# A change to a kernel

A Trainium2 kernel in raw Bass. Each change is traced through the code before it is run; then its result is given, and at the end why.

## The inputs

From the reference program:

~~~python
D_MODEL = 2048
BATCH = 1
SEQ = 512
DEPTH = 1
CTX_LEN = 256
GRID_W = 64
ROPE_BASE = 10000.0
EPS = 1e-6
NEG = -1e30
BLOCK = 128
MLA_HEADS = 8
MLA_NOPE = 128
MLA_ROPE = 64
MLA_V = 128
MLA_Q_RANK = 512
MLA_KV_RANK = 512
MLA_WIDTH = MLA_HEADS * MLA_V
SWA_HEADS = 16
SWA_KV_HEADS = 4
SWA_GROUP = SWA_HEADS // SWA_KV_HEADS
SWA_HEAD_DIM = 64
SWA_WIDTH = SWA_HEADS * SWA_HEAD_DIM
SWA_KV_WIDTH = SWA_KV_HEADS * SWA_HEAD_DIM
WINDOW = 128
IN_SPLITS = (MLA_Q_RANK, MLA_KV_RANK, MLA_ROPE, MLA_WIDTH,
             SWA_WIDTH, SWA_KV_WIDTH, SWA_KV_WIDTH, SWA_WIDTH,
             D_MODEL, D_MODEL)
IN_WIDTH = 512 + 512 + 64 + 1024 + 1024 + 256 + 256 + 1024 + 2 * D_MODEL
kernel_name = "hybrid_mla_swa_sink_gated_dit_block"
_drawn_inputs = setup_inputs
def setup_inputs(seed: int = 0) -> dict:
    key = jax.random.key(seed)
    ks = jax.random.split(key, 20)
    D = D_MODEL
    def nrm(k, shape, fan_in):
        return jax.random.normal(k, shape, jnp.float32) * (fan_in ** -0.5)
    return {
        "x": jax.random.normal(ks[0], (BATCH, SEQ, D), jnp.float32),
        "c": jax.random.normal(ks[1], (BATCH, D), jnp.float32),
        "ctx": jax.random.normal(ks[2], (BATCH, CTX_LEN, D), jnp.float32),
        "c_ctx": jax.random.normal(ks[3], (D,), jnp.float32),
        "w_ada": nrm(ks[4], (DEPTH, D, 3 * D), D),
        "b_ada": 0.02 * jax.random.normal(ks[5], (DEPTH, 3 * D), jnp.float32),
        "norm_g": 1.0 + 0.02 * jax.random.normal(ks[6], (DEPTH, D), jnp.float32),
        "w_in": nrm(ks[7], (DEPTH, D, IN_WIDTH), D),
        "b_in": 0.02 * jax.random.normal(ks[8], (DEPTH, IN_WIDTH), jnp.float32),
        "q_norm_g": 1.0 + 0.02 * jax.random.normal(ks[9], (DEPTH, MLA_Q_RANK), jnp.float32),
        "kv_norm_g": 1.0 + 0.02 * jax.random.normal(ks[10], (DEPTH, MLA_KV_RANK), jnp.float32),
        "w_uq": nrm(ks[11], (DEPTH, MLA_Q_RANK, MLA_HEADS * (MLA_NOPE + MLA_ROPE)), MLA_Q_RANK),
        "w_ukv": nrm(ks[12], (DEPTH, MLA_KV_RANK, MLA_HEADS * (MLA_NOPE + MLA_V)), MLA_KV_RANK),
        "sink": jax.random.normal(ks[13], (DEPTH, SWA_HEADS), jnp.float32),
        "w_branch_a": nrm(ks[14], (DEPTH, MLA_WIDTH, D), MLA_WIDTH),
        "w_branch_b": nrm(ks[15], (DEPTH, SWA_WIDTH, D), SWA_WIDTH),
        "w_out": nrm(ks[16], (DEPTH, D, D), D),
        "final_g": 1.0 + 0.02 * jax.random.normal(ks[17], (D,), jnp.float32),
    }
def setup_inputs(seed=0):
    import zlib
    import numpy as np
    out = dict(_drawn_inputs(seed))
    spreads = {}
    factors = {'b_ada': 5.177,
     'norm_g': 8.0,
     'b_in': 7.587,
     'q_norm_g': 8.0,
     'kv_norm_g': 8.0,
     'sink': 8.0,
     'final_g': 2.826}
    for name, (base, spread) in spreads.items():
        noise = np.random.default_rng([zlib.crc32(name.encode()), seed]).standard_normal(out[name].shape)
        drawn = base * np.exp(spread * noise) if base else spread * noise
        out[name] = __import__('jax').numpy.asarray(drawn.astype(out[name].dtype))
    for name, factor in factors.items():
        out[name] = (out[name] * factor).astype(out[name].dtype)
    return out
~~~

## The kernel

This version passes the check below. Parts that the changes do not touch are left out, as marked.

~~~python
import concourse.bass as bass
from concourse import mybir
from contextlib import ExitStack
F32 = mybir.dt.float32
F32R = mybir.dt.float32r
ALU = mybir.AluOpType
ACT = mybir.ActivationFunctionType
AX = mybir.AxisListType
P = 128
D = 2048
SEQ, CTX = 512, 256
TOK = SEQ + CTX
# ... lines 13 to 17 left out
MLA_HEADS, NOPE, ROPE = 8, 128, 64
MLA_SCALE = float(NOPE + ROPE) ** -0.5
SWA_HEADS, KV_GROUPS, HD = 16, 4, 64
GROUP = SWA_HEADS // KV_GROUPS
SWA_SCALE = float(HD) ** -0.5
QB = SEQ // P
# ... lines 24 to 33 left out
U_MLA = U_SWA + KV_GROUPS * 8 - 4
U_MG = U_MLA + MLA_HEADS * 4
U_OUT = U_MG + KT * 6
U_END = U_OUT + 32
B_SWA, B_MLA, B_MG = 13, 13 + 16, 13 + 16 + 8
B_END = B_MG + 32
# ... lines 40 to 57 left out
def build(nc, xT_d, x_d, cT_d, gate_w_d, pair_d, b_adaT_d, b_gate_d, norm_gT_d, stream_d, biasT_d, qn_gT_d, kvn_gT_d,
          sink_d, final_g_d, cos_d, sin_d, rot_d, ident_d, masks_d, out_d):
    es = ExitStack()
    with es:
        base = (nc.sbuf_base + 63) // 64 * 64
        KB = 1024
        def at(name, off_kb, shape, dt=F32):
            return nc.alloc_sbuf_tensor_at(name, shape, dt, offset=base + int(off_kb * KB))
# ... lines 66 to 74 left out
        cos = at("cos", 96, [P, SEQ])
        sin = at("sin", 98, [P, SEQ])
# ... lines 77 to 82 left out
        D0 = 105
        bias = small[:, 0:B_END]
# ... lines 85 to 118 left out
        kpe_lo = at("kpe_lo", D0 + 23, [P, TOK], F32R)
        ks_f = at("ks_f", D0 + 26, [P, 2, TOK])
        vT_f = at("vT_f", D0 + 32, [P, 2, TOK])
        kraw = at("kraw", D0 + 38, [P, 2, TOK])
        krot = at("krot", D0 + 44, [P, SEQ])
        nsq_kv = at("nsq_kv", D0 + 46, [P, RT, TOK])
        nsq_q = at("nsq_q", D0 + 58, [P, RT, SEQ])
        nrstd = at("nrstd", D0 + 46, [P, 2, TOK])
        q_st = at("q_st", D0 + 38, [P, GROUP, SEQ], F32R)
        k_hi2 = at("k_hi2", D0 + 46, [P, TOK], F32R)
        k_lo2 = at("k_lo2", D0 + 49, [P, TOK], F32R)
        v_st = at("v_st", D0 + 52, [P, QB + CB, P], F32R)
# ... lines 131 to 137 stand in the diff
        qf2 = at("qf2", D0 + 94.25, [P, 2, SEQ])
        gate_e = at("gate_e", D0 + 80.25, [P, SEQ])
        qt = at("qt", D0 + 98.25, [P, SEQ])
        o_low = at("o_low", D0 + 100.25, [64, SEQ])
        qn_hi = at("qn_hi", D0 + 0, [P, SEQ], F32R)
        qn_lo = at("qn_lo", D0 + 2, [P, SEQ], F32R)
        qr_st = at("qr_st", D0 + 4, [P, SEQ], F32R)
        kn_hi = at("kn_hi", D0 + 6, [P, TOK], F32R)
        kn_lo = at("kn_lo", D0 + 9, [P, TOK], F32R)
        v_hi = at("v_hi", D0 + 12, [P, QB + CB, P], F32R)
        v_lo = at("v_lo", D0 + 15, [P, QB + CB, P], F32R)
        qrf = at("qrf", D0 + 18, [64, SEQ])
# ... lines 150 to 155 left out
        prob = at("prob", D0 + 96, [P, 2, TOK])
        a_gate = at("a_gate", D0 + 90, [P, SEQ])
# ... lines 158 to 176 left out
        ps = es.enter_context(nc.psum_tensor("ps", [P, 8, 512], F32))
# ... lines 178 to 182 left out
        w_hi_done, w_lo_done, w_used = sems("w_hi_done w_lo_done w_used")
# ... lines 184 to 193 left out
        swa_q_out, swa_q_rotated, swa_q_step, swa_q_mixed, swa_q_hi, swa_q_lo = sems("swa_q_out swa_q_rotated swa_q_step swa_q_mixed swa_q_hi swa_q_lo")
# ... lines 195 to 197 left out
        swa_gate_z, swa_gate_exp, swa_gate_step, swa_gated, swa_gated_hi, swa_gated_lo, swa_spilled = sems(
            "swa_gate_z swa_gate_exp swa_gate_step swa_gated swa_gated_hi swa_gated_lo swa_spilled")
        mla_v_proj, mla_qr_proj = sem("mla_v_proj"), sem("mla_qr_proj")
        mla_qk_hi, mla_qk_lo, mla_qr_out, mla_q_rotated, mla_q_step, mla_q_mixed, mla_qr_hi, mla_qr_lo = sems(
            "mla_qk_hi mla_qk_lo mla_qr_out mla_q_rotated mla_q_step mla_q_mixed mla_qr_hi mla_qr_lo")
# ... lines 203 to 205 left out
        mla_gate_z, mla_gate_exp, mla_gate_step, mla_free, mla_gated_hi, mla_gated_lo, mla_spilled = sems(
            "mla_gate_z mla_gate_exp mla_gate_step mla_free mla_gated_hi mla_gated_lo mla_spilled")
# ... lines 208 to 223 left out
        def _(sp):
# ... lines 225 to 227 left out
            consts = [(pair, pair_d), (b_ada, b_adaT_d), (norm_g, norm_gT_d), (bias, biasT_d), (qn_g, qn_gT_d),
                      (kvn_g, kvn_gT_d), (sink, sink_d), (ident[:, :], ident_d), (rot[:, :], rot_d),
                      (masks_f[:, :, :], masks_d), (cos[:, :], cos_d), (sin[:, :], sin_d)]
            for dst, src in consts:
                sp.dma_start(dst, src).then_inc(const_in, 16)
            def load(u, s):
                sp.wait_ge(w_lo_done, u - (RAWS - 1))
                sp.dma_start(raw[:, s, :], (stream_d[u] if isinstance(u, int) else stream_d[bass.ds(u, 1)].rearrange("u p n -> (u p) n"))).then_inc(raw_full[s], 16)
# ... lines 236 to 250 left out
            for g in range(KV_GROUPS):
# ... lines 252 to 258 left out
            with sp.Fori(0, MLA_HEADS - 1) as h:
                head_loads(h, range(4))
                spill(spill_a[bass.ds(h, 1)], a_stage[:, :, :], mla_gated_hi, mla_gated_lo, h + 1, mla_spilled)
            head_loads(MLA_HEADS - 1, range(3))
            sp.wait_ge(swa_spilled, 9 * 16)
            sp.wait_ge(w_used, U_MG - 2)
# ... lines 265 to 270 left out
            def merge_loads(r):
                for j in range(4):
                    for i in range(6):
                        if i < 4:
                            n = r * 16 + (4 * j + i)
                            sp.wait_ge(g_lo_done, n + 1)
                            sp.dma_start(g_w[:, :], gate_w_d[n] if isinstance(n, int) else
                                         gate_w_d[bass.ds(n, 1)].rearrange("u p n -> (u p) n")).then_inc(gate_w_in, 16)
# ... lines 279 to 286 left out
                sp.dma_start(spill_gate[r] if isinstance(r, int) else spill_gate[bass.ds(r, 1)].rearrange("c v n -> (c v) n"),
# ... lines 288 to 291 left out
            sp.wait_ge(w_used, U_OUT - 1)
# ... lines 293 to 296 left out
            sp.wait_ge(w_used, U_OUT)
# ... lines 298 to 308 left out
        def _(g):
            def split_lo(u, s, w):
                g.wait_ge(w_hi_done, u + 1)
                g.tensor_tensor(w_lo[:, w, :], raw[:, s, :], w_hi[:, w, :].bitcast(F32), ALU.subtract).then_inc(w_lo_done, 1)
            g.wait_ge(x_rstd, 1)
            for i in range(4):
                for k in range(4 * i, 4 * i + 4):
                    g.tensor_tensor(xT[:, k, :], xT[:, k, :], rstd[:, :], ALU.mult).then_inc(x_normed, 1)
                g.wait_ge(scale_made, i + 1)
                for k in range(4 * i, 4 * i + 4):
                    g.wait_ge(x_normed, k + 1)
                    for v, c in ((0, slice(0, SEQ)), (1, slice(SEQ, TOK))):
                        ins = g.tensor_scalar(xT[:, k, c], xT[:, k, c], scale1[:, k, v:v + 1], shift[:, k, v:v + 1], ALU.mult, ALU.add)
                    ins.then_inc(h_made, 1)
            g.wait_ge(w_lo_done, U_Z)
# ... lines 324 to 329 left out
        def _(pe):
            mm = nc.tensor.matmul
            PASS = ((w_hi, 0), (w_hi, 1), (w_lo, 0))
            def ada_unit(u, a, bank):
                pe.wait_ge(w_lo_done, u + 1)
# ... lines 335 to 338 left out
                ins.then_inc(w_used, 1)
# ... lines 340 to 346 left out
            def proj(w, kts, lat, ctx, k0=0, parts=None):
                for k in kts:
                    kk = k - k0
                    for n, (wt, lo) in enumerate(PASS):
                        wk = (parts[wt is w_lo] if parts else wt[:, w, :])[:, kk * P:kk * P + P]
                        st, sp_ = k == 0 and n == 0, k == KT - 1 and n == 2
                        ins = mm(lat, wk, (h_lo if lo else h_hi)[:, k, :], start=st, stop=sp_)
                        if ctx is not None:
                            ins = mm(ctx, wk, (hc_lo if lo else hc_hi)[:, k, :], start=st, stop=sp_)
                return ins
            def proj_tile(u, par, lat, ctx):
                for half in range(2):
                    pe.wait_ge(w_lo_done, u + half + 1)
                    proj((par + half) % WS, range(half * 8, half * 8 + 8), lat, ctx, half * 8).then_inc(w_used, 1)
            pe.wait_ge(silu_ready, 1)
            for n in range(CHUNKS):
# ... lines 363 to 379 left out
                if i >= 0:
                    u = early_unit(i)
                    pe.wait_ge(w_lo_done, u + 1)
                    if i == EARLY - 1:
                        pe.wait_ge(ada_row_ready, CHUNKS - 1)
                    for k in range(8):
# ... lines 386 to 389 left out
                        ins = proj(0, [k], *z_out(i), 0, w_parts(u))
                    ins.then_inc(w_used, 1)
            for t in range(EARLY):
                pe.wait_ge(w_lo_done, U_S + t + 1)
                for k in range(8, KT):
                    if t == 0:
                        pe.wait_ge(h_ready, k + 1)
                    ins = proj(t % WS, [k], *z_out(t), 8)
                ins.then_inc(w_used, 1)
# ... lines 399 to 442 left out
            def swa_scores(g, s):
# ... lines 444 to 449 left out
                elif s == 0:
                    pe.wait_ge(swa_q_lo, g * 4 + 2)
# ... lines 452 to 454 left out
                if s == 3 * GROUP:
                    pe.wait_ge(swa_q_lo, g * 4 + 4)
# ... lines 457 to 467 left out
            def swa_filler(g, s):
                shares = 2 if g < KV_GROUPS - 1 else 4
                f, part = s // shares, s % shares
                u = U_SWA + 8 * g + f
                if part == 0:
                    pe.wait_ge(w_lo_done, u + 1)
                    if f in (2, 4) and g < KV_GROUPS - 1:
# ... lines 475 to 479 left out
                ks = range((f % 2) * 8 + part * (8 // shares), (f % 2) * 8 + (part + 1) * (8 // shares))
                ins = proj(u % WS, ks, ps[:, 7, :], None, (f % 2) * 8)
                if part == shares - 1:
                    ins.then_inc(w_used, 1)
# ... lines 484 to 502 left out
            for g in range(KV_GROUPS):
                last = g == KV_GROUPS - 1
                for s in range(16):
# ... lines 506 to 508 left out
                    if s in ROTATE and not last:
# ... lines 510 to 513 left out
                    if s % GROUP == 0 and g + s:
                        blk = g * QB + s // GROUP - 1
                        if blk % QB in (1, 2) and not last:
# ... lines 517 to 519 left out
                    if s == 15 and not last:
                        swa_scores(g + 1, 0)
            swa_values(KV_GROUPS - 1, QB - 1)
# ... lines 523 to 539 left out
            def mla_transpose(h, s):
                tb = two_banks(4)
                pe.wait_ge(mla_prob, h * QB + (s + 1))
                if s >= 1:
                    pe.wait_ge(mla_pT_lo, h * QB + s)
                for k in range(QB + CB):
                    ins = nc.tensor.transpose(tb[:, k * P:k * P + P], prob[:, s % 2, k * P:k * P + P], ident[:, :])
                ins.then_inc(mla_pT, 1)
            lat, cx = slice(0, SEQ), slice(SEQ, TOK)
            pe.wait_ge(n_lo, RT)
            pe.wait_ge(swa_gate_z, 8)
            with pe.Fori(0, MLA_HEADS) as h:
                u0 = U_MLA
                def kv_proj(c0, b):
                    return mla_proj(0, 0, [
                        (ps[:, b, :], c0, lambda k: ckv_hi[:, k, lat], lambda k: ckv_lo[:, k, lat]),
# ... lines 556 to 566 stand in the diff
                    for p, (vv, pt) in enumerate(((v_hi, pt_hi), (v_lo, pt_hi), (v_hi, pt_lo))):
                        if p != 1:
                            pe.wait_ge(mla_pT_lo if p else mla_pT_hi, h * QB + (2 * half + 2))
                        for k in range(QB + CB):
                            ins = mm(ps[:, 6, cols], vv[:, k, :], pt[:, k, cols], start=p == 0 and k == 0,
                                     stop=p == 2 and k == QB + CB - 1)
                    return ins
                pe.wait_ge(w_lo_done, h * 4 + (u0 + 1))
                kv_proj(P, 2).then_inc(mla_v_proj, 1)
                kv_proj(0, 0).then_inc(w_used, 1)
                pe.wait_ge(mla_v_out, h + 1)
                for k in range(QB + CB):
                    ins = nc.tensor.transpose(two_banks(4)[:, k * P:k * P + P], prob[:, 0, k * P:k * P + P], ident[:, :])
                ins.then_inc(mla_v_T, 1)
                pe.wait_ge(mla_free, h + 1)
                pe.wait_ge(swa_out_free, 17)
                pe.wait_ge(n_lo, 2 * RT)
                pe.wait_ge(w_lo_done, h * 4 + (u0 + 2))
                q_proj(P, 6).then_inc(mla_qr_proj, 1)
                pe.wait_ge(mla_v_lo, h + 1)
# ... lines 587 to 602 stand in the diff
                pe.wait_ge(gate_row_ready, r + 1)
                for j in range(4):
                    u0 = U_MG + 6 * j
                    b0 = 4 * (j % 2)
                    def gate_tile(i):
                        k = 4 * j + i
                        pe.wait_ge(g_lo_done, r * 16 + (k + 2))
                        mm(ps[0:2, 6, :], silu_r[:, k, 0:2], g_hi[:, :], start=k == 0, stop=False)
                        mm(ps[0:2, 6, :], silu_r[:, k, 0:2], g_lo[:, :], start=False, stop=k == KT - 1).then_inc(g_used, 1)
                    pe.wait_ge(mg_free, r * 4 + (j + 1))
                    for i in range(4):
                        pe.wait_ge(w_lo_done, r * 24 + (u0 + i + 1))
                        proj(i % 2, range(i % 2 * 8, i % 2 * 8 + 8), ps[:, b0 + i // 2, :], None, i % 2 * 8).then_inc(w_used, 1)
                        gate_tile(i)
                    pe.wait_ge(mg_free, r * 4 + (j + 2))
                    for i, x in enumerate((B, A)):
                        pe.wait_ge((b_in, a_in)[i], (32, 8 * 16)[i])
                        pe.wait_ge(w_lo_done, r * 24 + (u0 + 4 + i + 1))
# ... lines 621 to 624 left out
                        ins.then_inc(w_used, 1)
# ... lines 626 to 629 left out
            with pe.Fori(0, 2) as r:
                for par in range(2):
                    if par:
                        pe.wait_ge(gate_ready, 4)
                    for c in range(8):
                        pe.wait_ge(w_lo_done, U_OUT + par * 8 + c + 1 + r * 16)
# ... lines 636 to 648 left out
                        ins.then_inc(w_used, 1)
        @block.scalar
        def _(act):
            def split_hi(c, off=0, per=0):
                if per == 0:
                    act.wait_ge(raw_full[c % RAWS], (c // RAWS + 1) * 16)
                    if w_slot(c)[1] > 0:
                        act.wait_ge(w_used, w_slot(c)[1])
                    act.copy(w_parts(c)[0], raw[:, c % RAWS, :]).then_inc(w_hi_done, 1)
                else:
                    act.wait_ge(raw_full[c % RAWS], (off * (per // RAWS) + (c // RAWS + 1)) * 16)
                    act.wait_ge(w_used, off * per + (c - 1))
                    act.copy(w_hi[:, c % WS, :], raw[:, c % RAWS, :]).then_inc(w_hi_done, 1)
            def biased(dst, src, b):
                return act.activation(dst, src, ACT.Identity, bias=b)
            act.wait_ge(c_in, 16)
            act.activation(silu_e, cT, ACT.Exp, scale=-1.0).then_inc(silu_exp, 1)
            split_hi(0)
# ... lines 667 to 669 left out
            def row_out(n):
                act.wait_ge(w_used, chunk_unit(n) + 8)
# ... lines 672 to 679 left out
            for u in range(1, U_S + 1):
                split_hi(u)
# ... lines 682 to 689 left out
                if u == U_ROOT:
                    act.wait_ge(sq_added, KT)
                    act.wait_ge(const_made, 1)
                    act.activation(rstd[:, 0:SEQ], ps[:, 6, :], ACT.Sqrt, scale=1.0 / D, bias=eps_c)
                    act.activation(rstd[:, SEQ:TOK], ps[:, 7, 0:CTX], ACT.Sqrt, scale=1.0 / D, bias=eps_c).then_inc(x_root, 1)
# ... lines 695 to 701 left out
            split_hi(U_S + 1)
            h_hi_of(14)
            h_hi_of(15)
            def z_tile_out(t, used):
                lat, ctx = z_out(t)
                i = t // 2
                act.wait_ge(w_used, used)
                if t % 2:
                    biased(cq[:, i, :], lat, bias[:, t:t + 1]).then_inc(z_bank_free, 1)
                else:
                    biased(ckv[:, i, 0:SEQ], lat, bias[:, t:t + 1]).then_inc(z_bank_free, 1)
                    biased(ckv[:, i, SEQ:TOK], ctx, bias[:, t:t + 1]).then_inc(z_bank_free, 1)
            act.wait_ge(h_ready, KT)
            for t in range(EARLY):
                split_hi(U_S + t + 2)
                z_tile_out(t, U_S + t + 1)
            for t in range(EARLY, 8):
                u = U_Z + 2 * (t - EARLY)
                split_hi(u + 2)
                z_tile_out(t, u + 2)
                split_hi(u + 3)
            def rank_roots():
                act.wait_ge(n_sum, 1)
                for row, cols, src in ((0, slice(0, SEQ), ps[:, 5, :]), (0, slice(SEQ, TOK), ps[:, 6, 0:CTX]), (1, slice(0, SEQ), ps[:, 7, :])):
                    act.activation(nrstd[:, row, cols], src, ACT.Sqrt, scale=1.0 / RANK, bias=eps_c).then_inc(n_root, 1)
            for t in range(5):
                u = U_REST + 2 * t
                split_hi(u + 2)
                act.wait_ge(w_used, u + 2)
# ... lines 731 to 734 left out
                biased(kraw[:, t % 2, 0:SEQ], ps[:, t % 2, :], bias[:, 8 + t:9 + t])
                biased(kraw[:, t % 2, SEQ:TOK], ps[:, 2 + t % 2, 0:CTX], bias[:, 8 + t:9 + t]).then_inc(z_rest_out, 1)
                split_hi(u + 3)
# ... lines 738 to 746 left out
            split_hi(U_Q + 2)
            act.wait_ge(w_used, U_Q + 2)
            biased(qf2[:, 0, :], ps[:, 7, :], bias[:, B_SWA:B_SWA + 1]).then_inc(swa_q_out, 1)
            act.wait_ge(v_T_ready, 2)
            act.copy(vT_f[:, 1, :], two_banks(5)[:, 0:TOK]).then_inc(v_T_out, 1)
            split_hi(U_Q + 3)
            split_hi(U_Q + 4)
            act.wait_ge(w_used, U_Q + 4)
            biased(qf2[:, 1, :], ps[:, 4, :], bias[:, B_SWA + 1:B_SWA + 2]).then_inc(swa_q_out, 1)
            split_hi(U_Q + 5)
            act.wait_ge(n_scaled, 2 * RT)
            def swa_softmax(g, s):
# ... lines 759 to 762 left out
                    act.wait_ge(swa_pT, n - 1)
                act.activation(sprob[:, s % 2, 0:wn], two_banks(2 * (s % 2))[:, 769 - wn:769], ACT.Exp,
                               bias=neg_max[:, s % 2:s % 2 + 1], scale=SWA_SCALE,
                               accum_out=row_sum[:, s % 2:s % 2 + 1]).then_inc(swa_exp, 1)
            def swa_keys(g, part):
                kr = ks_f[64 * (g % 2):64 * (g % 2) + 64, g // 2, K_PARTS[part]]
                act.copy(k_hi2[0:64, K_PARTS[part]], kr)
                act.copy(k_hi2[64:P, K_PARTS[part]], kr).then_inc(swa_k_hi, 1)
            def swa_queries(g, part, j):
                n, c = 4 * g + 2 * part + j, Q_PARTS[part]
                act.wait_ge(swa_q_mixed, 2 * g + j + 1)
                act.copy(q_st[0:64, 2 * j, c], qf2[0:64, j, c])
# ... lines 775 to 782 stand in the diff
                act.copy(o_low[:, :], ps[64:P, 6, :]).then_inc(swa_out_low, 1)
            def swa_values_hi(g):
# ... lines 785 to 798 stand in the diff
                act.wait_ge(swa_spilled, (2 * g + j + 1) * 16)
                act.copy(s_stage[:, 0, :], b_T[:, j, :]).then_inc(swa_gated_hi, 1)
            for part in (0, 1):
                swa_keys(0, part)
            for j in range(2):
                swa_queries(0, 0, j)
            swa_softmax(0, 0)
            swa_keys(0, 2)
            for j in range(2):
                swa_queries(0, 1, j)
            swa_values_hi(0)
            for g in range(KV_GROUPS):
                last = g == KV_GROUPS - 1
                shares = 4 if last else 2
                for s in range(16):
# ... lines 814 to 817 left out
                    elif not last:
                        swa_keys(g + 1, 1)
                    if s % shares == shares - 1:
                        split_hi(U_SWA + 8 * g + s // shares + 2)
                        if s in (3, 7) and not last:
                            j = s // 4
                            act.wait_ge(w_used, U_SWA + 8 * g + 2 * j + 2)
                            if j == 0:
                                act.wait_ge(swa_q_lo, 4 * g + 4)
                            c = B_SWA + 4 * (g + 1) + j
                            biased(qf2[:, j, :], ps[:, 7, :], bias[:, c:c + 1]).then_inc(swa_q_out, 1)
# ... lines 829 to 834 left out
                    if s == 15 and not last:
# ... lines 836 to 839 left out
                    if s in (13, 14) and not last:
# ... lines 841 to 847 left out
                    if last and 4 <= s < 4 + RT:
                        act.wait_ge(swa_v_lo, KV_GROUPS)
                        act.wait_ge(swa_k_lo, 3 * KV_GROUPS)
                        act.copy(ckv_hi[:, s - 4, :], ckv[:, s - 4, :]).then_inc(n_hi, 1)
                    if s == (7 if last else 11):
# ... lines 853 to 855 left out
            swa_out_low_of(KV_GROUPS * QB - 1)
            for k in range(RT):
                act.copy(cq_hi[:, k, :], cq[:, k, :]).then_inc(n_hi, 1)
            swa_gated_hi_of(3, 0)
            swa_gated_hi_of(3, 1)
            act.wait_ge(n_lo, 2 * RT)
            def mla_softmax(h, s):
                act.wait_ge(mla_negmax, h * QB + (s + 1))
                if s >= 2:
                    act.wait_ge(mla_pT, h * QB + (s - 1))
                act.activation(prob[:, s % 2, :], two_banks(2 * (s % 2))[:, 0:TOK], ACT.Exp,
                               bias=neg_max[:, s % 2:s % 2 + 1], scale=MLA_SCALE,
                               accum_out=row_sum[:, s % 2:s % 2 + 1]).then_inc(mla_exp, 1)
# ... lines 869 to 897 stand in the diff
            act.wait_ge(mla_spilled, 9 * 16)
            act.wait_ge(nbias_made, 1)
            with act.Fori(0, 4) as r:
                for j in range(4):
                    u0 = U_MG + 6 * j
                    def gate_hi(i):
                        k = 4 * j + i
                        act.wait_ge(gate_w_in, (r * 16 + (k + 1)) * 16)
                        act.wait_ge(g_used, r * 16 + k) if k else act.wait_ge(gate_row_ready, r + 1)
                        act.copy(g_hi[:, :], g_w[:, :]).then_inc(g_hi_done, 1)
                    gate_hi(0)
                    split_hi(u0 + 2, r, 24)
                    gate_hi(1)
                    for i, sg in enumerate((sg_a, sg_b)):
                        act.wait_ge(w_used, r * 24 + (u0 + 2 * i + 2))
                        if i == 0:
                            act.wait_ge(mg_free, r * 4 + (j + 2))
                        else:
                            split_hi(u0 + 5, r, 24)
                        act.activation(sg[:, :], ps[:, 4 * (j % 2) + i, :], ACT.Exp, scale=-1.0,
                                       bias=nbias[:, bass.ds(r * 8 + (B_MG + 2 * j + i), 1)]).then_inc(mg_exp, 1)
                        if i == 0:
                            split_hi(u0 + 3, r, 24)
                            gate_hi(2)
                            split_hi(u0 + 4, r, 24)
# ... lines 923 to 927 left out
                    split_hi(u0 + 6, r, 24)
                    split_hi(u0 + 7, r, 24)
            act.wait_ge(w_used, U_OUT)
# ... lines 931 to 933 left out
            def out_chunk(r, par, last):
                for c in range(8):
                    if not (last and c >= 6):
                        split_hi(U_OUT + par * 8 + c + 2, r, 16)
                for t in range(QB):
# ... lines 939 to 943 left out
                    act.activation(y_sq[:, :], y[:, t, (2 * r + par) * 512:(2 * r + par) * 512 + 512], ACT.Square,
                                   accum_out=sumsq[:, (slice(col, col + 1) if isinstance(col, int) else bass.ds(col, 1))]).then_inc(o_squared, 1)
# ... lines 946 to 950 left out
            act.activation(tok_ms, tok_ms, ACT.Sqrt, scale=1.0 / D, bias=eps_c).then_inc(o_root, 1)
        @block.vector
        def _(dve):
            tt, ts, stt = dve.tensor_tensor, dve.tensor_scalar, dve.scalar_tensor_tensor
# ... lines 955 to 960 left out
            dve.memset(row_inv, 0.0).then_inc(mla_free, 1)
# ... lines 962 to 968 left out
            ts(silu_e, silu_e, 1.0, None, ALU.add).then_inc(silu_step, 1)
            dve.wait_ge(silu_step, 1)
            dve.reciprocal(silu_e, silu_e).then_inc(silu_step, 1)
            dve.wait_ge(silu_step, 2)
            tt(silu_c, silu_e, cT, ALU.mult).then_inc(silu_step, 1)
# ... lines 974 to 977 left out
            def split_lo(u):
                dve.wait_ge(w_hi_done, u + 1)
                tt(w_parts(u)[1], raw[:, u % RAWS, :], f(w_parts(u)[0]), ALU.subtract).then_inc(w_lo_done, 1)
            def column_out(n):
                part, cols = n % 2, slice(4 * (n // 2), 4 * (n // 2) + 4)
                dve.wait_ge(ada_col_ready, n + 1)
                tt((shift, scale1)[part][:, cols, :], ps[:, 2, 0:8].rearrange("p (f v) -> p f v", v=2),
                   b_ada[:, KT * part + cols.start:KT * part + cols.stop, :], ALU.add).then_inc(ada_col_out, 1)
                if part:
                    dve.wait_ge(ada_col_out, n + 1)
                    stt(scale1[:, cols, :], scale1[:, cols, :], 1.0, norm_g[:, cols, :], ALU.add, ALU.mult).then_inc(scale_made, 1)
# ... lines 989 to 993 left out
            for u in range(U_S):
                split_lo(u)
                if u == chunk_unit(1) + 2:
                    dve.wait_ge(const_in, 12 * 16)
                    ts(nbias, bias, -1.0, None, ALU.mult)
                    ts(sink8, sink, 1.0 / SWA_SCALE, None, ALU.mult).then_inc(nbias_made, 1)
                if u in column_after:
                    column_out(column_after[u])
                if u == U_ROOT:
                    dve.wait_ge(x_root, 1)
                    dve.reciprocal(rstd[:, :], rstd[:, :]).then_inc(x_rstd, 1)
# ... lines 1005 to 1013 left out
            for k in range(RT):
                tt(nsq_kv[:, k, :], ckv[:, k, :], ckv[:, k, :], ALU.mult).then_inc(n_sq, 1)
                tt(nsq_q[:, k, :], cq[:, k, :], cq[:, k, :], ALU.mult).then_inc(n_sq, 1)
            for t in range(3):
# ... lines 1018 to 1020 left out
                tt(krot[0:m, :], ps[0:m, 4, :], sin[0:m, :], ALU.mult).then_inc(k_step, 1)
                if t >= 1:
                    dve.tensor_copy(ks_f[:, t - 1, SEQ:TOK], kraw[:, t % 2, SEQ:TOK])
                tt(dst, kraw[0:m, t % 2, 0:SEQ], cos[0:m, :], ALU.mult).then_inc(k_step, 1)
                dve.wait_ge(k_step, 2 * t + 2)
                tt(dst, dst, krot[0:m, :], ALU.add).then_inc(k_roped, 1)
# ... lines 1027 to 1032 left out
            dve.reciprocal(nrstd[:, 0, :], nrstd[:, 0, :]).then_inc(n_rstd, 1)
            dve.reciprocal(nrstd[:, 1, 0:SEQ], nrstd[:, 1, 0:SEQ]).then_inc(n_rstd, 1)
            dve.wait_ge(n_rstd, 2)
            for k in range(RT):
                stt(ckv[:, k, :], ckv[:, k, :], kvn_g[:, k:k + 1], nrstd[:, 0, :], ALU.mult, ALU.mult).then_inc(n_scaled, 1)
                stt(cq[:, k, :], cq[:, k, :], qn_g[:, k:k + 1], nrstd[:, 1, 0:SEQ], ALU.mult, ALU.mult).then_inc(n_scaled, 1)
            def row_max(n, s, src, scores, max_done, negmax_done, scale):
# ... lines 1040 to 1042 left out
                ts(neg_max[:, s:s + 1], neg_raw[:, s:s + 1], scale, None, ALU.mult).then_inc(negmax_done, 1)
            def normalise(n, s, p, exp_done, inv_done, prob_done):
                dve.wait_ge(exp_done, n)
                dve.reciprocal(row_inv[:, s:s + 1], row_sum[:, s:s + 1]).then_inc(inv_done, 1)
                dve.wait_ge(inv_done, n)
                ts(p, p, row_inv[:, s:s + 1], None, ALU.mult).then_inc(prob_done, 1)
# ... lines 1049 to 1053 left out
            def sigmoid_of(e, n, step):
                ts(e, e, 1.0, None, ALU.add).then_inc(step, 1)
                dve.wait_ge(step, n + 1)
                dve.reciprocal(e, e).then_inc(step, 1)
                dve.wait_ge(step, n + 2)
            def swa_rope(n):
# ... lines 1060 to 1063 left out
                tt(qt[:, :], ps[:, (5 + j if n < 2 else 6), :], sin[:, :], ALU.mult)
                tt(qf2[:, j, :], qf2[:, j, :], cos[:, :], ALU.mult).then_inc(swa_q_step, 1)
                dve.wait_ge(swa_q_step, n + 1)
                tt(qf2[:, j, :], qf2[:, j, :], qt[:, :], ALU.add).then_inc(swa_q_mixed, 1)
            def swa_keys_lo(g, part):
                rows, c = slice(64 * (g % 2), 64 * (g % 2) + 64), K_PARTS[part]
                dve.wait_ge(swa_k_hi, 3 * g + part + 1)
                tt(k_lo2[0:64, c], ks_f[rows, g // 2, c], f(k_hi2[rows, c]), ALU.subtract)
                tt(k_lo2[64:P, c], ks_f[rows, g // 2, c], f(k_hi2[rows, c]), ALU.subtract).then_inc(swa_k_lo, 1)
            def swa_queries_lo(g, part, j):
                c = Q_PARTS[part]
                dve.wait_ge(swa_q_hi, 4 * g + 2 * part + j + 1)
                dve.wait_ge(swa_q_mixed, 2 * g + j + 1)
                tt(q_st[64:P, 2 * j, c], qf2[0:64, j, c], f(q_st[0:64, 2 * j, c]), ALU.subtract)
                tt(q_st[64:P, 2 * j + 1, c], qf2[64:P, j, c], f(q_hiT[64:P, c]), ALU.subtract).then_inc(swa_q_lo, 1)
            def swa_block_out(blk):
                g, b = blk // QB, blk % QB
                dve.wait_ge(swa_out_low, blk + 1)
                if g and b == 0:
                    dve.wait_ge(swa_gated_lo, 2 * g)
                for odd in range(2):
                    ins = tt(b_T[64 * odd:64 * odd + 64, :, b * P:b * P + P],
                             ps[0:64, 6, :].rearrange("p (j o n) -> p j o n", o=2, n=P)[:, :, odd, :],
                             o_low[:, :].rearrange("p (j o n) -> p j o n", o=2, n=P)[:, :, odd, :], ALU.add)
                ins.then_inc(swa_out_free, 1)
# ... lines 1089 to 1099 stand in the diff
                dve.wait_ge(swa_out_free, g * 4 + 5)
                tt(b_T[:, j, :], b_T[:, j, :], s_gate[:, j, :], ALU.mult).then_inc(swa_gated, 1)
            def swa_gated_lo_of(g, j):
                dve.wait_ge(swa_gated_hi, 2 * g + j + 1)
                tt(s_stage[:, 1, :], b_T[:, j, :], f(s_stage[:, 0, :]), ALU.subtract).then_inc(swa_gated_lo, 1)
            swa_rope(0)
            swa_rope(1)
            for part in (0, 1):
                swa_keys_lo(0, part)
            for j in range(2):
                swa_queries_lo(0, 0, j)
            swa_unit(0, 0)
# ... lines 1112 to 1115 left out
            for g in range(KV_GROUPS):
                last = g == KV_GROUPS - 1
                for s in range(16):
# ... lines 1119 to 1122 left out
                    elif not last:
                        swa_keys_lo(g + 1, 1)
                    if s in ((7, 15) if last else (11, 15)):
                        j = int(s == 15)
                        c = B_SWA + 4 * g + 2 + j
                        u = U_SWA + 8 * g + (0 if last else 4) + 2 * j + 2
                        dve.wait_ge(w_used, u)
                        ts(s_gate[:, j, :], ps[:, 7, :], bias[:, c:c + 1], None, ALU.add).then_inc(swa_gate_z, 1)
                    if n == 0 and g * 4 + b >= 1:
                        swa_block_out(g * 4 + b - 1)
                        if s == 0:
                            swa_values_lo(g)
                    dve.wait_ge(swa_pT_hi, g * 16 + s + 1)
                    tt(spt_lo[:, 0:nb, n, :], two_banks(4)[:, 0:nb * P].rearrange("p (k n) -> p k n", n=P),
                       f(spt_hi[:, 0:nb, n, :]), ALU.subtract).then_inc(swa_pT_lo, 1)
                    if s == 15 and not last:
                        swa_unit(g + 1, 0)
                        swa_keys_lo(g + 1, 2)
                        for j in range(2):
                            swa_queries_lo(g + 1, 1, j)
# ... lines 1143 to 1157 stand in the diff
                        swa_queries_lo(g + 1, 0, s - 13)
            for k in range(RT):
                dve.wait_ge(n_hi, k + 1)
                tt(ckv_lo[:, k, :], ckv[:, k, :], f(ckv_hi[:, k, :]), ALU.subtract).then_inc(n_lo, 1)
            swa_block_out(KV_GROUPS * QB - 1)
            for k in range(RT):
                dve.wait_ge(n_hi, RT + k + 1)
                tt(cq_lo[:, k, :], cq[:, k, :], f(cq_hi[:, k, :]), ALU.subtract).then_inc(n_lo, 1)
            swa_gate_of(3, 1)
            for j in range(2):
                swa_gated_of(3, j)
            for j in range(2):
                swa_gated_lo_of(3, j)
            dve.wait_ge(swa_spilled, 9 * 16)
            def mla_unit(h, s):
                n = h * QB + (s + 1)
                row_max(n, s % 2, two_banks(2 * (s % 2))[:, 0:TOK], mla_s, mla_max, mla_negmax, MLA_SCALE)
# ... lines 1175 to 1204 stand in the diff
                dve.wait_ge(mla_gate_step, h * 3 + 3)
                dve.wait_ge(mla_out, h + 1)
                tt(a_gate[:, :], ps[:, 6, :], a_gate[:, :], ALU.mult).then_inc(mla_free, 1)
                dve.wait_ge(mla_gated_hi, h + 1)
                tt(a_stage[:, 1, :], a_gate[:, :], f(a_stage[:, 0, :]), ALU.subtract).then_inc(mla_gated_lo, 1)
                dve.wait_ge(mla_gated_lo, h + 1)
            with dve.Fori(0, 4) as r:
                for j in range(4):
                    def gate_lo(i):
                        k = 4 * j + i
                        dve.wait_ge(g_hi_done, r * 16 + (k + 1))
                        tt(g_lo[:, :], g_w[:, :], f(g_hi[:, :]), ALU.subtract).then_inc(g_lo_done, 1)
                    gate_lo(0)
                    gate_lo(1)
                    for i, sg in enumerate((sg_a, sg_b)):
# ... lines 1220 to 1223 left out
                        sigmoid_of(sg[:, :], (r * 8 + (2 * j + i)) * 2, mg_step)
                    for i, sg in ((1, sg_b), (0, sg_a)):
                        dve.wait_ge(mg_step, r * 16 + (4 * j + 2 * i + 2))
                        dve.wait_ge(w_used, r * 24 + (U_MG + 6 * j + 6 - i))
                        tt(sg[:, :], sg[:, :], ps[:, 2 + i, :], ALU.mult).then_inc(mg_mixed, 1)
                    dve.wait_ge(mg_mixed, r * 8 + (2 * j + 2))
                    tt(m_f[:, bass.ds(r * 4 + j, 1), :].rearrange("p a n -> p (a n)"), sg_a[:, :], sg_b[:, :], ALU.add).then_inc(mg_free, 1)
# ... lines 1231 to 1236 left out
            for c in range(4):
                dve.wait_ge(gate_bc_sum, c + 1)
                gc = gate_bc[:, c * 512:c * 512 + 512]
                tt(gc, gc, ps[:, 4 + c, :], ALU.add).then_inc(gate_ready, 1)
# ... lines 1241 to 1244 left out
            with dve.Fori(0, 2) as r:
                for par in range(2):
                    cc = bass.ds(r * 1024 + par * 512, 512)
                    dve.wait_ge(w_used, r * 16 + (U_OUT + par * 8 + 8))
                    for t in range(QB):
                        n = (r * 2 + par) * QB + (t + 1)
                        tt(y_add[:, t, :], ps[:, 4 * par + t, :], gate_bc[:, cc], ALU.mult).then_inc(o_free, 1)
                        dve.wait_ge(o_free, n + 2 * QB)
                        tt(y[:, t, cc], y[:, t, cc], y_add[:, t, :], ALU.add).then_inc(o_added, 1)
            dve.wait_ge(o_squared, 4 * QB)
            dve.tensor_reduce(tok_ms, sumsq.rearrange("p (n t) -> p t n", t=QB), AX.X, ALU.add).then_inc(o_ms, 1)
            dve.wait_ge(o_root, 1)
            dve.reciprocal(tok_inv, tok_ms).then_inc(o_inv, 1)
            dve.wait_ge(o_inv, 1)
            for t in range(QB):
                stt(y[:, t, :], y[:, t, :], tok_inv[:, t:t + 1], fin_g[:, :], ALU.mult, ALU.mult).then_inc(o_final, 1)
def rope_tables(np):
# ... lines 1262 to 1277 left out
    return np.cos(ang).astype(np.float32), np.sin(ang).astype(np.float32), rot, np.eye(P, dtype=np.float32), masks
def kernel(**inputs):
# ... lines 1280 to 1292 left out
    for g in range(KV_GROUPS):
        swa_cols += [q_s + 256 * g, q_s + 256 * g + P, gate_b + 256 * g, gate_b + 256 * g + P]
        if g < KV_GROUPS - 1:
# ... lines 1296 to 1318 left out
    for h in range(MLA_HEADS):
        q0, k0 = h * (NOPE + ROPE), h * 256
        units.append(rank_unit(w_ukv, [(k0, k0 + 256)]))
# ... lines 1322 to 1338 left out
    cos, sin, rot, ident, masks = rope_tables(np)
    b_ada = a["b_ada"][0]
    data = {
# ... lines 1342 to 1355 left out
        "cos": cos, "sin": sin, "rot": rot, "ident": ident, "masks": masks,
# ... lines 1357 to 1367 left out
~~~

## The check

Each version is built for the chip and then run in the instruction-level simulator with its race detector on. The run must end, and the outputs must be finite and agree with the reference within bounds. A version can fail by a data race, a semaphore race, a deadlock, NaN or inf, wrong values, a read of memory that it has not written, or a refusal by the build. The simulator fills memory that was never written with NaN and refuses most reads of bytes that still belong to an earlier tile. The race detector takes semaphore waits and drains, with what follows from them, as order. Queue order serves between TensorE's matmuls and transposes, except in the row-tile case below; on another engine it does not order a compute instruction's write after an earlier compute instruction's read, whatever the distance. It also counts as data races, when nothing orders them, two engines on one PSUM bank and 32-partition quadrant, reads included; two matmuls from different row tiles of one tiling mode into one bank and quadrant; and two Pool instructions in which different Q7 cores both read or both write the same 16 partitions, the cores being counted from each operand's start partition. A wait on an engine's compute instruction covers its earlier compute instructions. Most reads of SBUF or PSUM bytes last written under another tensor's name are refused, padding included.

## Change 1, to the kernel above

~~~diff
--- before.py
+++ after.py
@@ -131,7 +131,7 @@
         spt_hi = at("spt_hi", D0 + 55, [P, 5, GROUP, P], F32R)
         spt_lo = at("spt_lo", D0 + 65, [P, 5, GROUP, P], F32R)
         sprob = at("sprob", D0 + 75, [P, 2, 5 * P + 1])
-        q_hiT = at("q_hiT", D0 + 80.25, [P, SEQ], F32R)
+        q_hiT = at("q_hiT", D0 + 100.25, [P, SEQ], F32R)
         s_gate = at("s_gate", D0 + 82.25, [P, 2, SEQ])
         b_T = at("b_T", D0 + 86.25, [P, 2, SEQ])
         s_stage = at("s_stage", D0 + 90.25, [P, 2, SEQ], F32R)
@@ -556,11 +556,11 @@
                         (ps[:, b + 1, 0:CTX], c0, lambda k: ckv_hi[:, k, cx], lambda k: ckv_lo[:, k, cx])])
                 def q_proj(c0, b):
                     return mla_proj(0, 1, [(ps[:, b, :], c0, lambda k: cq_hi[:, k, :], lambda k: cq_lo[:, k, :])])
-                def filler(part):
-                    if part % 2 == 0:
-                        pe.wait_ge(w_lo_done, h * 4 + (u0 + 3 + part // 2))
-                    ins = proj(part // 2, range(4 * part, 4 * part + 4), ps[:, 7, :], None, (part // 2) * 8)
-                    if part % 2 == 1:
+                def filler(k0, k1):
+                    if k0 % 8 == 0:
+                        pe.wait_ge(w_lo_done, h * 4 + (u0 + 3 + k0 // 8))
+                    ins = proj(k0 // 8, range(k0, k1), ps[:, 7, :], None, k0 // 8 * 8)
+                    if k1 % 8 == 0:
                         ins.then_inc(w_used, 1)
                 def values(half):
                     cols = slice(half * 256, half * 256 + 256)
@@ -587,16 +587,17 @@
                 q_proj(0, 4).then_inc(w_used, 1)
                 pe.wait_ge(mla_qr_out, h + 1)
                 mm(ps[:, 5, :], rot[0:64, :], qrf[:, :], start=True, stop=True).then_inc(mla_q_rotated, 1)
-                filler(0)
+                filler(0, 4)
                 pe.wait_ge(mla_qk_lo, h * 2 + 2)
                 pe.wait_ge(mla_qr_lo, h + 1)
                 mla_scores(h, 0)
                 for s in range(QB - 1):
                     mla_scores(h, s + 1)
-                    filler(s + 1)
+                    filler(*((4, 8), (8, 12), (12, 14))[s])
                     mla_transpose(h, s)
                 values(0)
                 mla_transpose(h, QB - 1)
+                filler(14, 16)
                 values(1).then_inc(mla_out, 1)
             pe.wait_ge(mla_free, MLA_HEADS + 1)
             with pe.Fori(0, 4) as r:
@@ -775,8 +776,6 @@
                 act.copy(q_st[0:64, 2 * j + 1, c], qf2[64:P, j, c])
                 if n:
                     act.wait_ge(swa_q_lo, n)
-                if g:
-                    act.wait_ge(swa_gate_step, 6 * g - 3)
                 act.copy(q_hiT[64:P, c], qf2[64:P, j, c]).then_inc(swa_q_hi, 1)
             def swa_out_low_of(blk):
                 act.wait_ge(swa_out, blk + 1)
@@ -785,14 +784,8 @@
                 act.copy(v_st[:, :, 0:64], vT_of(g)).then_inc(swa_v_hi, 1)
             def swa_gate_exp_of(g, j):
                 act.wait_ge(swa_gate_z, 2 * g + j + 1)
-                if j == 0:
-                    act.wait_ge(swa_q_lo, 4 * g + 4)
-                    if g:
-                        act.wait_ge(swa_gate_step, 6 * g)
-                else:
-                    act.wait_ge(swa_gate_step, 6 * g + 3)
-                    if g < KV_GROUPS - 1:
-                        act.wait_ge(swa_q_lo, 4 * g + 8)
+                if g + j:
+                    act.wait_ge(swa_gate_step, 3 * (2 * g + j))
                 act.activation(gate_e[:, :], s_gate[:, j, :], ACT.Exp, scale=-1.0).then_inc(swa_gate_exp, 1)
             def swa_gated_hi_of(g, j):
                 act.wait_ge(swa_gated, 2 * g + j + 1)
@@ -869,29 +862,30 @@
             with act.Fori(0, MLA_HEADS) as h:
                 u0 = U_MLA
                 act.wait_ge(mla_v_proj, h + 1)
-                act.wait_ge(mla_free, h + 1)
                 act.copy(prob[:, 0, :], two_banks(2)[:, 0:TOK]).then_inc(mla_v_out, 1)
-                split_hi(u0 + 2, h, 4)
+                act.wait_ge(w_used, h * 4 + (u0 + 1))
                 act.copy(kn_hi[:, :], two_banks(0)[:, 0:TOK]).then_inc(mla_qk_hi, 1)
                 act.wait_ge(mla_v_T, h + 1)
                 act.copy(v_hi[:, :, :], two_banks(4)[:, 0:TOK].rearrange("p (k n) -> p k n", n=P)).then_inc(mla_v_hi, 1)
+                split_hi(u0 + 2, h, 4)
                 act.wait_ge(mla_qr_proj, h + 1)
                 act.copy(qrf[:, :], ps[0:64, 6, :]).then_inc(mla_qr_out, 1)
-                split_hi(u0 + 3, h, 4)
+                act.wait_ge(w_used, h * 4 + (u0 + 2))
                 act.copy(qn_hi[:, :], ps[:, 4, :]).then_inc(mla_qk_hi, 1)
                 act.wait_ge(mla_q_mixed, h + 1)
                 act.copy(qr_st[0:64, :], qrf[:, :]).then_inc(mla_qr_hi, 1)
+                split_hi(u0 + 3, h, 4)
                 mla_softmax(h, 0)
                 for s in range(QB):
                     if s < QB - 1:
                         mla_softmax(h, s + 1)
-                    if s % 2 == 0:
-                        split_hi(u0 + 4 + s // 2, h, 4)
+                    if s == 0:
+                        split_hi(u0 + 4, h, 4)
                     act.wait_ge(mla_pT, h * QB + (s + 1))
                     act.copy(pt_hi[:, :, s * P:s * P + P], two_banks(4)[:, 0:TOK].rearrange("p (k n) -> p k n", n=P)).then_inc(mla_pT_hi, 1)
-                    if s == QB - 2:
-                        act.wait_ge(mla_gate_z, h + 1)
-                        act.activation(prob[:, 0, 0:SEQ], a_gate[:, :], ACT.Exp, scale=-1.0).then_inc(mla_gate_exp, 1)
+                split_hi(u0 + 5, h, 4)
+                act.wait_ge(mla_gate_z, h + 1)
+                act.activation(prob[:, 1, 0:SEQ], a_gate[:, :], ACT.Exp, scale=-1.0).then_inc(mla_gate_exp, 1)
                 act.wait_ge(mla_free, h + 2)
                 act.wait_ge(mla_spilled, (h + 1) * 16)
                 act.copy(a_stage[:, 0, :], a_gate[:, :]).then_inc(mla_gated_hi, 1)
@@ -1089,11 +1083,18 @@
             def swa_values_lo(g):
                 dve.wait_ge(swa_v_hi, g + 1)
                 tt(v_st[:, :, 64:P], vT_of(g), f(v_st[:, :, 0:64]), ALU.subtract).then_inc(swa_v_lo, 1)
-            def swa_gate_of(g, j):
-                n = 2 * g + j
-                dve.wait_ge(swa_gate_exp, n + 1)
-                sigmoid_of(gate_e[:, :], n * 3, swa_gate_step)
-                tt(s_gate[:, j, :], s_gate[:, j, :], gate_e[:, :], ALU.mult).then_inc(swa_gate_step, 1)
+            def swa_gate_of(g, j, pieces=range(4)):
+                n = 3 * (2 * g + j)
+                for p in pieces:
+                    if p == 0:
+                        dve.wait_ge(swa_gate_exp, 2 * g + j + 1)
+                        ts(gate_e[:, :], gate_e[:, :], 1.0, None, ALU.add).then_inc(swa_gate_step, 1)
+                        dve.wait_ge(swa_gate_step, n + 1)
+                    ins = dve.reciprocal(gate_e[:, p * P:p * P + P], gate_e[:, p * P:p * P + P])
+                    if p == 3:
+                        ins.then_inc(swa_gate_step, 1)
+                        dve.wait_ge(swa_gate_step, n + 2)
+                        tt(s_gate[:, j, :], s_gate[:, j, :], gate_e[:, :], ALU.mult).then_inc(swa_gate_step, 1)
             def swa_gated_of(g, j):
                 n = 2 * g + j
                 dve.wait_ge(swa_gate_step, n * 3 + 3)
@@ -1143,15 +1144,19 @@
                     if s in ROTATE and not last:
                         swa_rope(2 * g + 2 + ROTATE.index(s))
                     if g and s == 0:
-                        swa_gate_of(g - 1, 1)
+                        swa_gate_of(g - 1, 1, (1, 2))
                         swa_gated_of(g - 1, 0)
                     if g and s == 1:
+                        swa_gate_of(g - 1, 1, (3,))
                         swa_gated_of(g - 1, 1)
                         swa_gated_lo_of(g - 1, 0)
                     if g and s == 2:
                         swa_gated_lo_of(g - 1, 1)
-                    if s == (8 if last else 12):
-                        swa_gate_of(g, 0)
+                    p = s - (8 if last else 12)
+                    if 0 <= p < 4:
+                        swa_gate_of(g, 0, (p,))
+                    if s == 15 and not last:
+                        swa_gate_of(g, 1, (0,))
                     if s in (13, 14) and not last:
                         if s == 13:
                             swa_keys_lo(g + 1, 0)
@@ -1175,30 +1180,31 @@
                 normalise(n, s % 2, prob[:, s % 2, :], mla_exp, mla_inv, mla_prob)
             with dve.Fori(0, MLA_HEADS) as h:
                 u0 = U_MLA
+                rope_cos, rope_sin = prob[0:64, 1, 0:SEQ], a_gate[0:64, :]
                 dve.wait_ge(mla_qk_hi, h * 2 + 1)
                 tt(kn_lo[:, :], two_banks(0)[:, 0:TOK], f(kn_hi[:, :]), ALU.subtract).then_inc(mla_qk_lo, 1)
                 dve.wait_ge(mla_v_hi, h + 1)
                 tt(v_lo[:, :, :], two_banks(4)[:, 0:TOK].rearrange("p (k n) -> p k n", n=P), f(v_hi[:, :, :]), ALU.subtract).then_inc(mla_v_lo, 1)
+                dve.wait_ge(mla_qr_out, h + 1)
+                tt(rope_cos, qrf[:, :], cos[0:64, :], ALU.mult)
+                dve.wait_ge(mla_q_rotated, h + 1)
+                tt(rope_sin, ps[0:64, 5, :], sin[0:64, :], ALU.mult).then_inc(mla_q_step, 1)
+                dve.wait_ge(mla_q_step, h + 1)
+                tt(qrf[:, :], rope_cos, rope_sin, ALU.add).then_inc(mla_q_mixed, 1)
                 dve.wait_ge(mla_qk_hi, h * 2 + 2)
                 tt(qn_lo[:, :], ps[:, 4, :], f(qn_hi[:, :]), ALU.subtract).then_inc(mla_qk_lo, 1)
-                dve.wait_ge(mla_q_rotated, h + 1)
-                tt(a_gate[0:64, :], ps[0:64, 5, :], sin[0:64, :], ALU.mult)
-                tt(qrf[:, :], qrf[:, :], cos[0:64, :], ALU.mult).then_inc(mla_q_step, 1)
-                dve.wait_ge(mla_q_step, h + 1)
-                tt(qrf[:, :], qrf[:, :], a_gate[0:64, :], ALU.add).then_inc(mla_q_mixed, 1)
                 dve.wait_ge(mla_qr_hi, h + 1)
                 tt(qr_st[64:P, :], qrf[:, :], f(qr_st[0:64, :]), ALU.subtract).then_inc(mla_qr_lo, 1)
                 mla_unit(h, 0)
                 for s in range(QB):
                     if s < QB - 1:
                         mla_unit(h, s + 1)
-                    if s == QB - 2:
-                        dve.wait_ge(w_used, h * 4 + (u0 + 4))
-                        ts(a_gate[:, :], ps[:, 7, :], bias[:, bass.ds(h + B_MLA, 1)], None, ALU.add).then_inc(mla_gate_z, 1)
                     dve.wait_ge(mla_pT_hi, h * QB + (s + 1))
                     tt(pt_lo[:, :, s * P:s * P + P], two_banks(4)[:, 0:TOK].rearrange("p (k n) -> p k n", n=P),
                        f(pt_hi[:, :, s * P:s * P + P]), ALU.subtract).then_inc(mla_pT_lo, 1)
-                e = prob[:, 0, 0:SEQ]
+                dve.wait_ge(w_used, h * 4 + (u0 + 4))
+                ts(a_gate[:, :], ps[:, 7, :], bias[:, bass.ds(h + B_MLA, 1)], None, ALU.add).then_inc(mla_gate_z, 1)
+                e = prob[:, 1, 0:SEQ]
                 dve.wait_ge(mla_gate_exp, h + 1)
                 sigmoid_of(e, h * 3, mla_gate_step)
                 tt(a_gate[:, :], a_gate[:, :], e, ALU.mult).then_inc(mla_gate_step, 1)
~~~

### Trace

**Step 1. The hunks in order.**
- `q_hiT` moves from D0+80.25 (the bytes of `gate_e`) to D0+100.25 (the bytes of `o_low`).
- PE `filler` takes a k range. The shares become (0,4), (4,8), (8,12), (12,14), (14,16) in bank 7, with increments of `w_used`.
- ACT `swa_queries` drops its wait on `swa_gate_step`. `swa_gate_exp_of` drops its waits on `swa_q_lo`.
- The ACT MLA loop drops the wait on `mla_free` h+1 and moves `split_hi` of u0+2, u0+3 and u0+5. Two plain `w_used` waits are added, and the gate exponential goes to `prob[:, 1]` after the loop.
- DVE `swa_gate_of` is cut into pieces with new call places.
- The DVE MLA rope uses `prob[0:64, 1]` and `a_gate[0:64]`. The gate bias moves after the s loop, and `e` becomes `prob[:, 1]`.

**Step 2. Does `q_hiT` collide with `o_low`?** `o_low` is `[64, SEQ]`, and its writer is `act.copy(o_low[:, :], ps[64:P, 6, :])`, on partitions 0-63. The printed accesses to `q_hiT` are the copy into `q_hiT[64:P, c]` and the read `f(q_hiT[64:P, c])`, on partitions 64-127. The offsets are the same and the partitions disjoint, so neither name reads the other's bytes. Its end at D0+102.25 is also `o_low`'s end, so space does not grow. `qt` ends at D0+100.25. Tenants of those upper partitions before the SWA phase are left out. ACT has waited on `w_used` U_Q+4, `n_scaled` 2*RT and `swa_q_mixed` before the first write.

**Step 3. The dropped SWA waits.** WAR on `q_hiT`: write n waits on `swa_q_lo` n, so read n has ended. For `gate_e`, the surviving wait is 3*(2g+j): 0 is skipped, then 3, 6, 9 up to 21. These equal the old 6g and 6g+3. The exponential also waits on `swa_gate_z`, which follows earlier DVE work. The remaining question is whether the removed waits protected other data. The `q_st` copies stand before the removed wait in each call and follow softmaxes that waited on the PE's scores. The `qf2` overwrite keeps its own wait on `swa_q_lo` 4g+4. Nothing printed is uncovered.

**Step 4. Gate pieces, counts.** For g=0, j=0, s=12 gives p=0: wait `swa_gate_exp` 1, `ts` brings the step to 1, wait 1, reciprocal of columns 0-127. s=13 and 14 do pieces 1 and 2 with no increment. s=15 does piece 3: step 2, wait 2, product, step 3. Then `swa_gate_of(0, 1, (0,))` waits on `swa_gate_exp` 2 and brings step to 4. At g=1, s=0 come pieces 1 and 2, then `swa_gated_of(0, 0)`, which needs 3. s=1 does piece 3: steps 5 and 6, then `swa_gated_of(0, 1)` needs 6. For g=3, pieces run at s=8 to 11 (steps 19-21), and `swa_gate_of(3, 1)` runs whole after the loop (22-24). The wait on n+2 covers the earlier uncounted reciprocals.

**Step 5. Can the new early piece deadlock?** DVE at g, s=15 now waits on `swa_gate_exp` 2g+2 before it starts the next group. Were ACT to issue that exponential after softmax (g+1, 1), there would be a cycle. The call itself is in left-out lines. The printed tail after ACT's loop has no `swa_gate_exp_of(3, 1)`, so that call lies inside the loop. The old version waited there on `swa_q_lo` 4g+8, which DVE reaches only in this same s=15 trip. The three left-out lines after `if s == (7 if last else 11):` leave room for it. Placed at s=15, ACT needs `swa_gate_z` 2g+2 and step 6g+3. DVE issues both before the new wait: the first near the top of the trip, the second in piece 3. On that placement there is no cycle, though the call line is unseen.

**Step 6. Filler arithmetic.** (0,4): wait U+3, slot 0. (4,8): no wait, slot 0, increment to U+3. (8,12): wait U+4, slot 1, kk 0-3. (12,14): kk 4-5, neither wait nor increment. (14,16): kk 6-7, increment to U+4. Start falls at k=0 and stop at k=15, each once. Bank 7 is not used by `values`, transposes or scores as printed. The next head's start in bank 7 follows PE's wait on `mla_free` h+1, which DVE raises after reading bank 7.

**Step 7. Split order and progress, head h, U=4h+u0.** ACT: v copy, wait U+1 (the `kv_proj(0, 0)` increment), `kn_hi`, `v_hi`, split u0+2 (needs U+1). PE meanwhile does `q_proj(P, 6)` with unit u0+1, split earlier. ACT copies `qrf`, waits for U+2, which follows `mla_v_lo`, and copies `qn_hi`. DVE's rope needs only `mla_qr_out` and `mla_q_rotated`, both ahead of filler (0,4). Then split u0+3 needs U+2, and filler (8,12) comes later. At s=0, split u0+4 needs U+3, given by filler (4,8) in PE trip 0 before transpose 0. Split u0+5 needs U+4, given after transpose 3; that needs `mla_prob` 4 and `mla_pT_lo` 3, both available. No split moved ahead of its old place, and all still precede the `mla_free` h+2 wait, so SP's spill order does not close a cycle. The loads for head 7 are partly unseen.

**Step 8. `prob[:, 0]` without the `mla_free` wait.** For h≥1 ACT already waited for (h-1)+2 = h+1 at the previous head's end. For h=0 the DVE memset gives 1, and ACT's wait on `n_lo` 2*RT covers DVE's older uses of those bytes. The last reader, transpose 2, is covered by `mla_pT`.

**Step 9. `prob[0:64, 1]` as rope scratch.** At h=0 its bytes, D0+99 to 101, lay under `qt` and `o_low`. DVE's last read of `o_low` is followed by its wait on `swa_out_free` 17 in `swa_gated_of(3, ...)`. At h≥1 the last PE reader is transpose 3, which `mla_pT_hi` implies. DVE's own read of `e` is closed by `dve.wait_ge(mla_gate_step, h * 3 + 3)`. Within the head, the add waits on `mla_q_step`, which is counted on `rope_sin` and also covers the uncounted `rope_cos`, including its read of `qrf`. PE's read of `qrf` is closed by `mla_q_rotated`. Softmax (h,1) overwrites the scratch only after `mla_negmax`. Both SBUF inputs of the add start at partition 0, so the quadrant hazard in the Trainium skill's VectorE page does not arise.

**Step 10. The late gate.** The `a_gate` write follows the `rope_sin` read through `mla_q_mixed`, ACT, and `mla_qr_hi`. ACT writes `prob[:, 1, 0:SEQ]` after `mla_pT` h*4+4, so PE's reads and DVE's normalise are over. DVE reads bank 7 while PE may be in bank 6; the PSUM page's rule is by bank and quadrant, so these are separate. `a_gate` from the previous head was read by ACT (`mla_gated_hi`) and by DVE (`mla_gated_lo`), both waited on.

**Step 11. PSUM around the moved rope.** DVE reads bank 5 while ACT may read bank 4. Then `qn_lo` reads bank 4 after `mla_qk_hi` 2h+2. PE's scores wait on `mla_qk_lo` 2h+2 and `mla_qr_lo`, which cover all of it.

**Step 12. Weighing.** No fault follows from the printed lines. The riskiest new access is `rope_cos` in `prob[0:64, 1]`, closed by `mla_pT_hi` and the wait on `mla_gate_step` h*3+3. The residual doubts are the unseen place of `swa_gate_exp_of(g, 1)`, which could only mean deadlock, and early tenants under `q_hiT`. The forecast is a pass.

Verdict before the run: it passes the check (chance of passing: 87 in 100).

### Result

The version passed the check.

## Why change 1 passed

A near version deadlocked:

~~~text
DeadlockException: Deadlock detected!
simulate(): machine quiescent with 47 timeline(s) still parked — deadlock:
  core 0 I-351: parked on SemWait { wait: SyncWait { sync_type: semaphore, id: 209, ant_name: Some("mla_gated_hi"), wait_mode: sem_ge_reg, wait_value: None, wait_reg: Some("SP_tmp_348") }, receive_overhead_ns: 0 }
  core 0 I-4756: parked on SemWait { wait: SyncWait { sync_type: semaphore, id: 203, ant_name: Some("mla_probT_lo"), wait_mode: sem_ge_reg, wait_value: None, wait_reg: Some("PE_tmp_4722") }, receive_overhead_ns: 29 }
~~~

From that version to this one:

~~~diff
--- before.py
+++ after.py
@@ -880,8 +880,9 @@
                     if s < QB - 1:
                         mla_softmax(h, s + 1)
-                    if s % 2 == 0:
-                        split_hi(u0 + 4 + s // 2, h, 4)
+                    if s == 0:
+                        split_hi(u0 + 4, h, 4)
                     act.wait_ge(mla_pT, h * QB + (s + 1))
                     act.copy(pt_hi[:, :, s * P:s * P + P], two_banks(4)[:, 0:TOK].rearrange("p (k n) -> p k n", n=P)).then_inc(mla_pT_hi, 1)
+                split_hi(u0 + 5, h, 4)
                 act.wait_ge(mla_gate_z, h + 1)
                 act.activation(prob[:, 1, 0:SEQ], a_gate[:, :], ACT.Exp, scale=-1.0).then_inc(mla_gate_exp, 1)
~~~

The easiest place to break is the split of unit `u0 + 5`. `split_hi(u0 + 5, h, 4)` waits on `w_used` 4h+u0+4. That count now comes only from `filler(14, 16)`, which PE issues after `mla_transpose(h, QB - 1)`. This transpose waits on `mla_pT_lo` 4h+3, DVE raises that count only after `mla_pT_hi` 4h+3, and ACT raises `mla_pT_hi` in its trip s=2.

In this version the split stands after the s loop, so ACT makes all four `pt_hi` copies first and the chain runs through.

The near version kept `if s % 2 == 0: split_hi(u0 + 4 + s // 2, h, 4)`. At s=2 ACT parks on `w_used` 4h+u0+4, ahead of the third `pt_hi` copy. DVE cannot make the third `pt_lo`, and PE parks before transpose 3. The message shows a PE register wait on `mla_probT_lo`, likely this one, and an SP wait on `mla_gated_hi`, which ACT raises only at the end of the head. The message does not print ACT's or DVE's waits. The deciding rule comes from the code: each queue stops at its unmet wait, and these waits form a ring.

The old `filler(3)` stood before `mla_transpose(h, 2)`, so the split at s=2 was safe there.

The trace in hindsight. The forecast was right. Step 7 decided it: it placed the `w_used` 4h+u0+4 increment after transpose 3 and found `mla_prob` 4 and `mla_pT_lo` 3 available by then, because the last split follows the loop. It did not say that the same split at s=2 would close a ring. 

Step 5 rested on the unseen call of `swa_gate_exp_of(g, 1)`, and step 2 on unseen earlier tenants of the upper partitions at D0+100.25. Step 7 left some of head 7's loads open. The pass settles all three for the simulator; none is settled for a chip (not run).

To carry over. When a matmul group's last share and its buffer-release increment move later in one engine's queue, find each wait that needs this increment on the other engines, and check that every count the mover now stands behind is raised ahead of that wait.
